# A change to a kernel

A Trainium2 kernel in Tile. Each change is traced through the code before it is run; then its result is given, and at the end why.

## The inputs

From the reference program:

~~~python
D_MODEL = 1024
BATCH = 1
SEQ = 1024
DEPTH = 1
CHUNK = 64
Q_BLOCK = 128
CONV_WIDTH = D_MODEL // 2
CONV_K = 3
DA_HEADS = 4
DA_HEAD_DIM = 64
DA_V_DIM = 2 * DA_HEAD_DIM
DA_QK_WIDTH = 2 * DA_HEADS * DA_HEAD_DIM
DA_V_WIDTH = DA_HEADS * DA_V_DIM
D_FF = 2816
ROPE_THETA = 10000.0
NORM_EPS = 1e-6
LAMBDA_STD = 0.1
IN_SPLITS = [CONV_WIDTH, CONV_WIDTH, CONV_WIDTH, DA_QK_WIDTH, DA_QK_WIDTH, DA_V_WIDTH, D_MODEL, D_MODEL]
IN_WIDTH = sum(IN_SPLITS)
kernel_name = "hybrid_conv_diffattn_macaron_block"
_drawn_inputs = setup_inputs
def setup_inputs(seed: int = 0) -> dict:
    key = jax.random.key(seed)
    ks = jax.random.split(key, 24)
    f32 = jnp.float32
    def w(k, shape, fan_in):
        return jax.random.normal(k, shape, f32) * (fan_in ** -0.5)
    def gain(k, shape):
        return 1.0 + 0.02 * jax.random.normal(k, shape, f32)
    L = DEPTH
    return {
        "x": jax.random.normal(ks[0], (BATCH, SEQ, D_MODEL), f32),
        "norm_ffn1": gain(ks[1], (L, D_MODEL)),
        "ffn1_gate": w(ks[2], (L, D_MODEL, D_FF), D_MODEL),
        "ffn1_up": w(ks[3], (L, D_MODEL, D_FF), D_MODEL),
        "ffn1_down": w(ks[4], (L, D_FF, D_MODEL), D_FF),
        "norm_mix": gain(ks[5], (L, D_MODEL)),
        "w_in": w(ks[6], (L, D_MODEL, IN_WIDTH), D_MODEL),
        "b_gate": 0.01 * jax.random.normal(ks[7], (L, 2 * D_MODEL), f32),
        "conv_w": w(ks[8], (L, CONV_K, CONV_WIDTH), CONV_K),
        "w_conv_out": w(ks[9], (L, CONV_WIDTH, D_MODEL), CONV_WIDTH),
        "lambda_q1": LAMBDA_STD * jax.random.normal(ks[10], (L, DA_HEAD_DIM), f32),
        "lambda_k1": LAMBDA_STD * jax.random.normal(ks[11], (L, DA_HEAD_DIM), f32),
        "lambda_q2": LAMBDA_STD * jax.random.normal(ks[12], (L, DA_HEAD_DIM), f32),
        "lambda_k2": LAMBDA_STD * jax.random.normal(ks[13], (L, DA_HEAD_DIM), f32),
        "subln_g": gain(ks[14], (L, DA_V_DIM)),
        "w_attn_out": w(ks[15], (L, DA_V_WIDTH, D_MODEL), DA_V_WIDTH),
        "w_o": w(ks[16], (L, D_MODEL, D_MODEL), D_MODEL),
        "norm_ffn2": gain(ks[17], (L, D_MODEL)),
        "ffn2_gate": w(ks[18], (L, D_MODEL, D_FF), D_MODEL),
        "ffn2_up": w(ks[19], (L, D_MODEL, D_FF), D_MODEL),
        "ffn2_down": w(ks[20], (L, D_FF, D_MODEL), D_FF),
        "norm_final": gain(ks[21], (D_MODEL,)),
    }
def setup_inputs(seed=0):
    import zlib
    import numpy as np
    out = dict(_drawn_inputs(seed))
    spreads = {}
    factors = {'norm_ffn1': 4.77,
     'b_gate': 26.346,
     'lambda_q1': 200.0,
     'subln_g': 41.768,
     'norm_ffn2': 21.657,
     'norm_final': 20.915,
     'lambda_q2': 43.28,
     'lambda_k2': 8.0}
    for name, (base, spread) in spreads.items():
        noise = np.random.default_rng([zlib.crc32(name.encode()), seed]).standard_normal(out[name].shape)
        drawn = base * np.exp(spread * noise) if base else spread * noise
        out[name] = __import__('jax').numpy.asarray(drawn.astype(out[name].dtype))
    for name, factor in factors.items():
        out[name] = (out[name] * factor).astype(out[name].dtype)
    return out
~~~

## The kernel

This version passes the check below. Parts that the changes do not touch are left out, as marked.

~~~python
import math
from collections import deque
from contextlib import ExitStack
import numpy as np
import concourse.bass as bass
import concourse.tile as tile
from concourse import mybir
from concourse._compat import with_exitstack
from concourse.masks import make_identity
F32 = mybir.dt.float32
F32R = mybir.dt.float32r
AF = mybir.ActivationFunctionType
ALU = mybir.AluOpType
AX = mybir.AxisListType
P = 128
SEQ = 1024
TH = 512
D = 1024
DFF = 2816
NFP = DFF // 256
NWP = 20
EPS = 1e-6
HEADS = 4
LAM_INIT = 0.8 - 0.6 * math.exp(-0.3 * 0)
NEG_BIG = -1.5e38
C_G1, C_GM, C_G2, C_GF = 0, 8, 16, 24
C_BG = 32
C_CW = 48
C_SUB = 60
C_N = 61
ORDER = (2, 1, 7, 6, 4, 5, 3)
A_STEPS = {7: (((0, 0), (0, 0), (1, 0), -1),), 6: (((0, 0), (1, 1), (0, 0), -1),), 5: (((1, 0), (1, 0), (1, 1), 1),)}
A_POST = {6: (((0, 1), (0, 1), (0, 0), -1),)}
A_USE = {1: (0, 0), 2: (0, 1), 3: (0, 1), 4: (1, 1), 5: (1, 0), 6: (0, 0), 7: (0, 0)}
B_STEPS = {7: (((0, 1), (1, 1), (0, 1), -1),), 6: (((0, 0), (0, 1), (0, 0), 1),),
           4: (((1, 0), (1, 0), (0, 0), -1),), 5: (((0, 0), (1, 1), (0, 0), -1),)}
B_USE = {1: (0, 0), 2: (1, 0), 3: (1, 1), 4: (1, 0), 5: (0, 0), 6: (0, 0), 7: (0, 1), 9: (0, 1)}
CHAIN = {2: "z", 1: "x", 7: "w", 6: "x", 4: "w", 5: "x", 3: "x"}
HEADS_OF = (2, 1, 7)
TAKES = {2: (0, 0), 1: (0, 0), 7: (1, 1), 6: (1, 0), 4: (1, 0), 5: (1, 1), 3: (0, 1)}
LAST = {(0, 0): 1, (1, 0): 4, (1, 1): 5, (0, 1): 3}
A_FIRST = {2: (0, 1), 1: (0, 0), 7: (1, 0), 6: (1, 1)}
C_FIRST = {2: (0, 0), 7: (1, 1), 6: (1, 0), 3: (0, 1)}
PLAIN = {(0, 0): 1, (1, 0): 2, (0, 1): 9, (1, 1): 3}
class Operands:
    def __init__(self, k):
        self.k = k
        self.made = {}
        self.left = {}
    def plan(self, i):
        if i in self.left or i in self.made:
            return
        self.left[i] = deque()
        def first():
            self.left[i].extend(self.tiles(i))
        self.left[i].append(None)
        def step():
            l = self.left[i]
            if not l:
                return
            if l[0] is None:
                l.popleft()
                first()
            l.popleft()()
        for _ in range(self.pieces(i)):
            self.k.bg.append(step)
    def get(self, i):
        if i not in self.left and i not in self.made:
            self.plan(i)
        l = self.left[i]
        if l and l[0] is None:
            l.popleft()
            l.extend(self.tiles(i))
        while l:
            l.popleft()()
        return self.made[i]
class Blocks(Operands):
    def __init__(self, k, nk):
        super().__init__(k)
        self.nk = nk
        self.q = [[None, None], [None, None]]
    def pieces(self, i):
        return self.nk
    def tiles(self, i):
        k = self.k
        hi, lo = self.made[i] = (k.t("Q", [P, self.nk, TH], F32R), k.t("Q", [P, self.nk, TH], F32R))
        def one(c):
            for dst, a, b, sign in B_STEPS.get(i, ()):
                d, a, b = (self.q[x][t][:, c, :] for x, t in (dst, a, b))
                k.tt(d, a, b, ALU.add if sign > 0 else ALU.subtract)
            x, t = B_USE[i]
            k.split(self.q[x][t][:, c, :], hi[:, c], lo[:, c], key="b")
        return [lambda c=c: one(c) for c in range(self.nk)]
class Stream(Operands):
    def __init__(self, k, src, chunks):
        super().__init__(k)
        self.src, self.chunks = src, chunks
        self.raw = {}
    def load(self, x):
        i, c = x
        j0, j1 = self.chunks[c]
        r = self.raw[x] = self.k.t("Q", [P, j1 - j0, TH], F32R)
        self.k.nc.sync.dma_start(r.bitcast(F32), self.src[i][:, j0:j1, :])
    def spans(self, x):
        j0, j1 = self.chunks[x[1]]
        return [slice(a, min(a + 2, j1 - j0)) for a in range(0, j1 - j0, 2)]
    def pieces(self, x):
        return len(self.spans(x))
    def tiles(self, x):
        k = self.k
        lo = self.raw.pop(x)
        hi = k.t("Q", list(lo.shape), F32R)
        self.made[x] = hi, lo
        return [lambda s=s: k.split(lo[:, s].bitcast(F32), hi[:, s], lo[:, s], key="b") for s in self.spans(x)]
class K:
    BUFS = {"Q": 19, "A": 4, "F": 4, "C": 10}
    AHEAD = 4
    BG = 4
    HP = 400
    def __init__(self, ctx, tc, io):
        self.tc = tc
        self.nc = tc.nc
        self.io = io
        self.n = 0
        ep = lambda **kw: ctx.enter_context(tc.tile_pool(**kw))
        self.sb = ep(name="sb", bufs=1)
        self.psum = ep(name="psum", bufs=1, space=bass.MemoryType.PSUM)
        self.dram = ep(name="dram", bufs=1, space=bass.MemoryType.DRAM)
        self.acc = {}
        self.queue = deque()
        self.bg = deque()
        self.rot = self.na = 0
        self.halves = deque()
        self.fixed = False
    def t(self, tag, shape, dtype=F32, bufs=None):
        self.n += 1
        return self.sb.tile(shape, dtype, tag=tag, name=f"{tag}_{self.n}", bufs=bufs or self.BUFS.get(tag, 1))
    def C(self, dtype=F32):
        return self.t("C", [P, TH], dtype)
    PS_BUFS = {"ps": 1, "sc": 2, "ot": 1, "at": 2}
    def ps(self, tag="ps"):
        self.n += 1
        w = SEQ if tag == "sc" else TH
        return self.psum.tile([P, w], F32, tag=tag, name=f"{tag}_{self.n}", bufs=self.PS_BUFS[tag])
    def psd(self):
        kind = ("sc", "at", "sc", "ps", "half", "ot", "half", "at")[self.rot % 8]
        self.rot += 1
        if kind == "half":
            return self.halves.popleft()
        r = self.ps(kind)
        if kind == "sc":
            self.halves.append(r[:, TH:])
            return r[:, :TH]
        return r
    def dt(self, name, shape):
        return self.dram.tile(shape, F32, tag=name, name=name)
    def submit(self, prep, run):
        self.queue.append((run, prep()))
        if len(self.queue) > self.AHEAD:
            self.step()
    def step(self):
        run, a = self.queue.popleft()
        run(a)
    def flush(self):
        while self.queue:
            self.step()
        self.rot, self.halves = 0, deque()
    def background(self, n=None):
        for _ in range(min(len(self.bg), n or self.BG)):
            self.bg.popleft()()
    def share(self, key, frac):
        a = self.acc.get(key, 0.0) + frac
        hit = a >= 1.0 - 1e-9
        self.acc[key] = a - 1.0 if hit else a
        return hit
    def tt(self, out, a, b, op, pool=0.0, key="tt"):
        e = self.nc.gpsimd if self.share(key, pool) else self.nc.vector
        e.tensor_tensor(out, a, b, op)
    def split(self, src, hi, lo, hi_act=1.0, lo_pool=0.0, key="s"):
        if self.share(key + "h", hi_act):
            self.nc.scalar.copy(hi, src)
        else:
            self.nc.vector.tensor_copy(hi, src)
        self.tt(lo, src, hi.bitcast(F32), ALU.subtract, lo_pool, key + "l")
    def a_sums(self, steps, get):
        for dst, a, b, sign in steps:
            self.tt(get(*dst), get(*a), get(*b), ALU.add if sign > 0 else ALU.subtract)
    def make_a(self, i, get, nk):
        self.na += 1
        o = self.t("AF"[self.na % 2], [P, 2, nk, P], F32R)
        self.split(get(*A_USE[i]), o[:, 0], o[:, 1], key="a")
        return o
    def mm3(self, ps, a, b, nk, first=True):
        hi, lo = b
        mm = lambda *x, **kw: self.nc.tensor.matmul(*x, skip_group_check=True, **kw)
        for k in range(nk):
            mm(ps, a[:, 0, k], hi[:, k], start=first and k == 0, stop=False)
            mm(ps, a[:, 0, k], lo[:, k], start=False, stop=False)
            mm(ps, a[:, 1, k], hi[:, k], start=False, stop=k == nk - 1)
    def load_raw(self, src):
        r = self.t("Q", [P, 2, 8, P])
        self.nc.sync.dma_start(r, src)
        return r
    def pair_jobs(self, raw, B, done, single=None):
        nc = self.nc
        C, bank = {}, {}
        def job(n, i):
            def prep():
                get = lambda o, k: raw[:, o, 4 * k : 4 * k + 4, :]
                self.a_sums(A_STEPS.get(i, ()), get)
                a = self.make_a(i, get, 4)
                self.a_sums(A_POST.get(i, ()), get)
                return a
            def run(a):
                b = B.get(i)
                if i in HEADS_OF:
                    bank[CHAIN[i]] = self.psd()
                ps = bank[CHAIN[i]]
                self.mm3(ps, a, b, 4, i in HEADS_OF)
                if n + 1 < len(ORDER):
                    B.plan(ORDER[n + 1])
                self.background()
                o, t = TAKES[i]
                if (o, t) not in C and LAST[o, t] == i and single is not None:
                    single(o, t, ps)
                    return
                if (o, t) not in C:
                    C[o, t] = self.C()
                    nc.scalar.copy(C[o, t], ps)
                else:
                    nc.vector.tensor_tensor(C[o, t], C[o, t], ps, ALU.add)
                if LAST[o, t] == i:
                    done(o, t, C[o, t])
            return prep, run
        return [job(n, i) for n, i in enumerate(ORDER)]
    def plain_jobs(self, raws, B, dones):
        made, acc = {}, {}
        def job(x, o, t, n, kk):
            def prep():
                if t == 0:
                    self.na += 1
                    a = made[x, o, kk] = self.t("AF"[self.na % 2], [P, 2, 4, P], F32R)
                    self.split(raws[x][:, o, 4 * kk : 4 * kk + 4, :], a[:, 0], a[:, 1], key="pa")
                return made[x, o, kk]
            def run(a):
                hi, lo = B.get(PLAIN[kk, t])
                if n == 0:
                    acc[x, o, t] = self.psd()
                ps = acc[x, o, t]
                mm = self.nc.tensor.matmul
                for q in range(4):
                    mm(ps, a[:, 0, q], hi[:, q], start=n == q == 0, stop=False)
                    mm(ps, a[:, 0, q], lo[:, q], start=False, stop=False)
                    mm(ps, a[:, 1, q], hi[:, q], start=False, stop=n == 1 and q == 3)
                self.background()
                if n == 1:
                    c = self.C()
                    self.nc.scalar.copy(c, ps)
                    dones[x](o, t, c)
            return prep, run
        return [job(x, o, t, n, kk) for t in range(2) for n, kk in enumerate((t, 1 - t)) for x in range(len(raws)) for o in range(2)]
    def two(self, a, b):
        return [x for ab in zip(a, b) for x in ab]
    def res(self, nks, W, B, key, h, scale, done, ahead=None, pre=None):
        nc = self.nc
        bank = {}
        steps = [(i, c) for i in ORDER for c in range(len(nks))]
        end = len(nks) - 1
        def job(m, i, c, j):
            nk = nks[c]
            get = lambda o, k: W(o, k, c)[:, :nk, j * P : (j + 1) * P]
            both = lambda o, k: W(o, k, c)[:, :nk, j * P : (j + 2) * P]
            def prep():
                if m == 0 and j == 0:
                    B.get(key(i, c))
                if j == 0 and m + 1 < len(steps):
                    B.plan(key(*steps[m + 1]))
                if j % 2 == 0:
                    self.a_sums(A_STEPS.get(i, ()), both)
                a = self.make_a(i, get, nk)
                if j % 2:
                    self.a_sums(A_POST.get(i, ()), lambda o, k: W(o, k, c)[:, :nk, (j - 1) * P : (j + 1) * P])
                return a
            def run(a):
                b = B.get(key(i, c))
                if m == j == 0:
                    self.fixed = True
                if c == 0 and i in HEADS_OF:
                    if CHAIN[i] == "x":
                        if j % 2 == 0:
                            bank["sc"] = self.ps("sc")
                        bank["x", j] = bank["sc"][:, j % 2 * TH : (j % 2 + 1) * TH]
                    else:
                        bank[CHAIN[i], j] = self.ps(("at", "ps", "at", "ot")[j])
                ps = bank[CHAIN[i], j]
                self.mm3(ps, a, b, nk, c == 0 and i in HEADS_OF)
                self.background(2 if i in (2, 1, 7, 6) else None)
                if c < end:
                    return
                o, t = TAKES[i]
                hs = h[o][t][:, j, :]
                nc.vector.scalar_tensor_tensor(hs, ps, scale, hs, ALU.mult, ALU.add)
                if i == 4:
                    done(0, 0, j)
                if LAST[o, t] == i != 1:
                    done(o, t, j)
                if m == len(steps) - 1 and j == 3:
                    self.fixed, self.rot, self.halves = False, 0, deque()
            return prep, run
# ... lines 310 to 318 left out
    def add_square(self, st, t, sq):
        if t not in st:
            st[t] = [sq, 1]
            return
        a = st[t][0]
        if st[t][1] == 1:
            self.nc.vector.scalar_tensor_tensor(a, a, D * EPS / P, sq, ALU.add, ALU.add)
        else:
            self.tt(a, a, sq, ALU.add)
        st[t][1] += 1
    def rstd(self, ps, n, width):
        nc = self.nc
        y = self.C()[:, :width]
        v = self.C()[:, :width]
        nc.scalar.activation(y, ps, AF.Abs_reciprocal_sqrt, scale=1.0 / n)
        nc.vector.scalar_tensor_tensor(v, ps, 0.5 / n, y, ALU.mult, ALU.mult)
        nc.vector.tensor_tensor(v, v, y, ALU.mult)
        nc.vector.scalar_tensor_tensor(v, v, -1.5, y, ALU.add, ALU.mult)
        return v
    def rstd_light(self, ps, n):
        nc = self.nc
        y, v, a = self.C(), self.C(), self.C()
        nc.scalar.activation(y, ps, AF.Abs_reciprocal_sqrt, bias=self.eps, scale=1.0 / n)
        nc.vector.tensor_scalar(v, ps, 0.5 / n, 0.5 * EPS, ALU.mult, ALU.add)
        nc.scalar.activation(a, y, AF.Square)
        nc.gpsimd.tensor_tensor(v, a, v, ALU.mult)
        nc.vector.scalar_tensor_tensor(a, v, -1.5, y, ALU.add, ALU.mult)
        return a
    def setup(self):
        nc = self.nc
        self.cst = self.t("cst", [P, C_N])
        nc.sync.dma_start(self.cst, self.io["consts"])
        self.ones = self.t("ones", [P, P])
        nc.vector.memset(self.ones, 1.0)
        self.eps = self.t("eps", [P, 1])
        nc.vector.memset(self.eps, EPS)
        self.ng = self.t("ng", [P, 32])
        nc.vector.tensor_scalar(self.ng, self.cst[:, 0:32], -1.0, None, ALU.mult)
    def ffn_loads(self, wg, wu):
        return [self.load_raw(wg[0]), self.load_raw(wu[0])]
    def ffn_in(self, raws, B, wg, wu, gd, j0=0):
        nc = self.nc
        for j in range(j0, NFP):
            rg, ru = raws
            G = {}
            def gate_done(o, t, c, G=G):
                G[o, t] = c
                nc.scalar.activation(c, c, AF.Silu)
            def gate_single(o, t, ps, G=G):
                G[o, t] = self.C()
                nc.scalar.activation(G[o, t], ps, AF.Silu)
            def up_done(o, t, c, G=G, j=j):
                self.tt(G[o, t], G[o, t], c, ALU.mult)
                self.finished(G, o, t, gd, j)
            def up_single(o, t, ps, G=G, j=j):
                nc.vector.tensor_tensor(G[o, t], G[o, t], ps, ALU.mult)
                self.finished(G, o, t, gd, j)
# ... lines 376 to 396 left out
    CH = ((0, 3), (3, 7), (7, 11))
    def ffn_out(self, hsrc, gd, wd, done, pre=None):
        nc = self.nc
        h = done.h = [[None, None], [None, None]]
        B = Stream(self, gd, self.CH)
        W = {}
        def ahead(i, c):
            B.load((i, c))
            if i in A_FIRST:
                o, kk = A_FIRST[i]
                j0, j1 = self.CH[c]
                W[o, kk, c] = self.t("Q", [P, j1 - j0, TH])
                nc.sync.dma_start(W[o, kk, c], wd[kk, o, :, j0:j1, :])
            if i in C_FIRST and c == 1:
                o, t = C_FIRST[i]
                h[o][t] = self.t("Q", [P, 4, TH])
                nc.sync.dma_start(h[o][t], hsrc[o][t])
        self.res([b - a for a, b in self.CH], lambda *x: W[x], B, lambda i, c: (i, c), h, 0.5, done, ahead, pre)
    def load_h(self, src):
        h = [[None, None], [None, None]]
        for t in range(2):
            for o in range(2):
                h[o][t] = self.t("Q", [P, 4, TH])
                self.nc.sync.dma_start(h[o][t], src[o][t])
        return h
class Finish:
    def __init__(self, k, gcol, spill):
        self.k, self.gcol, self.spill = k, gcol, spill
        self.h = None
        self.st, self.cnt = {}, {0: 0, 1: 0}
        self.B = Blocks(k, 4)
# ... lines 428 to 446 left out
    def scale(self, t):
        k = self.k
        ps = k.ps() if k.fixed else k.psd()
        with k.tc.high_priority(offset=k.HP):
            k.nc.tensor.matmul(ps, k.ones, self.st[t][0], start=True, stop=True)
            self.r = k.rstd(ps, D, TH)
    def apply(self, t, a, b):
        u = self.B.q[a][t][:, b, :]
        with self.k.tc.high_priority(offset=self.k.HP):
            self.k.tt(u, u, self.r, ALU.mult)
    def after(self, t):
        for i in (1, 2) if t == 0 else (3, 9, 7):
            self.B.plan(i)
class Start:
# ... lines 461 to 464 left out
        raws = [k.t("Q", [P, 2, 8, P]) for _ in range(2)]
        self.st, self.r, self.s, self.A, self.acc, self.G = {}, {}, {}, {}, {}, {}
        self.B = Blocks(k, 4)
        self.B.q = self.h
# ... lines 469 to 483 left out
        self.raws = raws
    WARM = 20
    def gain(self, o, j, neg=False):
        c = C_G1 + 4 * o + j
        return (self.k.ng if neg else self.k.cst)[:, c : c + 1]
    def operand(self, o, t, js):
        nc = self.k.nc
        hi, lo = self.s[o, t]
        for j in js:
            src = self.h[o][t][:, j]
            nc.scalar.activation(hi[:, j], src, AF.Copy, scale=self.gain(o, j))
            nc.vector.scalar_tensor_tensor(lo[:, j], src, self.gain(o, j), hi[:, j].bitcast(F32), ALU.mult, ALU.subtract)
    def squares(self, o, t):
        k, nc = self.k, self.k.nc
        for j in range(4):
            sq = k.C()
            nc.scalar.activation(sq, self.h[o][t][:, j], AF.Square)
            k.add_square(self.st, t, sq)
    def norm(self, t):
        k, nc = self.k, self.k.nc
        ps = self.sc[1][:, :TH] if t == 0 else k.ps("at")
        nc.tensor.matmul(ps, k.ones, self.st[t][0], start=True, stop=True)
        self.r[t] = k.rstd(ps, D, TH)
    def apply(self, t, o):
        for j in range(4):
            u = self.h[o][t][:, j]
            self.k.nc.vector.scalar_tensor_tensor(u, u, self.gain(o, j, True), self.r[t], ALU.mult, ALU.mult)
    def weights(self, x, o, kk):
        k = self.k
        k.na += 1
        a = self.A[x, o, kk] = k.t("AF"[k.na % 2], [P, 2, 4, P], F32R)
        k.split(self.raws[x][:, o, 4 * kk : 4 * kk + 4, :], a[:, 0], a[:, 1], key="pa")
    def mm(self, x, o, t, kk):
        k = self.k
        if kk == 0:
            if t == 1 and x == 0:
                self.acc[x, o] = self.sc[1 - o][:, TH:]
            else:
                self.acc[x, o] = k.ps({(0, 1, 0): "ps", (0, 1, 1): "ot", (1, 1, 1): "ps"}.get((t, x, o), "at"))
        ps, a, (hi, lo) = self.acc[x, o], self.A[x, o, kk], self.s[kk, t]
        for q in range(4):
            for n, (y, z) in enumerate(((0, hi), (0, lo), (1, hi))):
                k.nc.tensor.matmul(ps, a[:, y, q], z[:, q], start=kk == q == n == 0, stop=kk == 1 and q == 3 and n == 2)
    def ev(self, x, o, t):
        k, nc = self.k, self.k.nc
        c = k.C()
        nc.vector.scalar_tensor_tensor(c, self.acc.pop((x, o)), -1.0, self.r[t], ALU.mult, ALU.mult)
        if x == 0:
            nc.scalar.activation(c, c, AF.Silu)
            self.G[o, t] = c
        else:
            g = self.G[o, t]
            k.tt(g, g, c, ALU.mult)
            k.finished(self.G, o, t, self.gd, 0)
    def run(self, load):
        k = self.k
        XO = [(0, 0), (0, 1), (1, 0), (1, 1)]
        B = self.B.get
        self.sc = [k.ps("sc"), k.ps("sc")]
        for _ in range(self.WARM):
            k.nc.tensor.matmul(self.sc[0][:, :P], k.ones, k.ones, start=True, stop=True)
        self.operand(0, 0, (0, 1))
        self.weights(0, 0, 0)
        self.operand(0, 0, (2, 3))
        self.mm(0, 0, 0, 0)
        for x, o in XO[1:]:
            self.weights(x, o, 0)
            self.mm(x, o, 0, 0)
        self.squares(0, 0)
        self.operand(1, 0, range(4))
        for o in range(2):
            self.weights(0, o, 1)
        self.mm(0, 0, 0, 1)
        self.squares(1, 0)
        for o in range(2):
            self.weights(1, o, 1)
        self.operand(0, 1, range(4))
        self.squares(0, 1)
        self.norm(0)
        self.mm(0, 1, 0, 1)
        self.operand(1, 1, range(4))
        self.squares(1, 1)
        raws = load()
        self.mm(1, 0, 0, 1)
        self.ev(0, 0, 0)
        self.ev(0, 1, 0)
        self.mm(1, 1, 0, 1)
        self.ev(1, 0, 0)
        self.ev(1, 1, 0)
        for x, o in XO[:2]:
            self.mm(x, o, 1, 0)
        self.apply(0, 0)
        self.norm(1)
        for x, o in XO[2:]:
            self.mm(x, o, 1, 0)
        B(1)
        self.apply(0, 1)
        self.mm(*XO[0], 1, 1)
        B(2)
        for x, o in XO[1:]:
            self.mm(x, o, 1, 1)
        self.apply(1, 1)
        for x, o in XO:
            self.ev(x, o, 1)
        self.apply(1, 0)
        self.B.plan(7)
        return raws
class FinishMix(Finish):
    def __init__(self, k, gcol, spill):
        super().__init__(k, gcol, spill)
        self.ud = {x: k.dt(f"ud{x[0]}{x[1]}", [P, 4, TH]) for x in ((0, 1),)}
    def apply(self, t, a, b):
        super().apply(t, a, b)
        if (a, t) in self.ud:
            self.k.nc.sync.dma_start(self.ud[a, t][:, b, :], self.B.q[a][t][:, b, :])
class FinishOut(Finish):
    def apply(self, t, a, b):
        super().apply(t, a, b)
        self.k.nc.sync.dma_start(self.k.io["out"][a, t, :, b, :], self.B.q[a][t][:, b, :])
    def after(self, t):
        pass
class Mixer:
    def __init__(self, k):
        self.k = k
        d = k.dt
        self.qk = {(w, p): d(f"qk{w}{p}", [4, 64, SEQ]) for w in "qk" for p in range(2)}
        self.vd = [d(f"vd{h}", [P, SEQ]) for h in range(HEADS)]
        self.yd = [[d(f"yd{a}{t}", [P, 2, TH]) for t in range(2)] for a in range(2)]
        self.od = [[d(f"od{a}{t}", [P, 2, TH]) for t in range(2)] for a in range(2)]
        self.gd = [[d(f"gd{w}{j}", [P, 4, TH]) for j in range(4)] for w in range(2)]
        self.zd = [d(f"zd{j}", [P, SEQ]) for j in range(4)]
    def constants(self):
        k, nc = self.k, self.k.nc
        self.ident = k.t("ident", [P, P])
        make_identity(nc, self.ident)
        mm = k.C()
        nc.gpsimd.memset(mm[:, 0:192], 0.0)
        nc.gpsimd.memset(mm[0:1, 0:64], 1.0)
        nc.gpsimd.memset(mm[0:1, 128:192], NEG_BIG)
        self.mask = k.t("msk", [P, 192], F32R)
        nc.vector.tensor_copy(self.mask, mm[:, 0:192])
        lam = k.C()
        lv = k.C()[:, 0:256]
        nc.sync.dma_start(lv, k.io["lambdas"])
        nc.vector.tensor_tensor(lam[:, 0:64], lv[:, 0:64], lv[:, 64:128], ALU.mult)
        nc.vector.tensor_tensor(lam[:, 64:128], lv[:, 128:192], lv[:, 192:256], ALU.mult)
        ls = k.t("lams", [P, 4])
        nc.vector.tensor_reduce(ls[:, 0:2], lam[:, 0:128].rearrange("p (a b) -> p a b", b=64), AX.X, ALU.add)
        nc.scalar.activation(ls[:, 2:4], ls[:, 0:2], AF.Exp)
        self.nlam = k.t("nlam", [P, 1])
        nc.vector.tensor_tensor(self.nlam, ls[:, 3:4], ls[:, 2:3], ALU.subtract)
        nc.vector.tensor_scalar(self.nlam, self.nlam, LAM_INIT, None, ALU.subtract)
        self.gsub = k.t("gsub", [P, 1])
        nc.vector.tensor_scalar(self.gsub, k.cst[:, C_SUB : C_SUB + 1], -(1.0 - LAM_INIT), None, ALU.mult)
    def rope_done(self, which, p):
        k, nc = self.k, self.k.nc
        X = {}
        def done(o, t, c):
            X[o, t] = c
            if (1 - o, t) not in X:
                return
            x1, x2 = X[0, t], X[1, t]
            cos, sin = self.cs[:, 0, t * TH : (t + 1) * TH], self.cs[:, 1, t * TH : (t + 1) * TH]
            b, d = k.C(), k.C()
            tt = k.tt
            tt(b, x2, sin, ALU.mult)
            tt(d, x1, sin, ALU.mult)
            tt(x1, x1, cos, ALU.mult)
            tt(x2, x2, cos, ALU.mult)
            tt(x1, x1, b, ALU.subtract)
            tt(x2, x2, d, ALU.add)
            dst = self.qk[which, p]
            for hh, x in ((0, x1), (1, x2)):
                for c4 in range(4):
                    nc.sync.dma_start(dst[c4, 32 * hh : 32 * hh + 32, t * TH : (t + 1) * TH], x[32 * c4 : 32 * c4 + 32, :])
        return done
    def v_done(self, p):
        def done(o, t, c):
            self.k.nc.sync.dma_start(self.vd[2 * p + o][:, t * TH : (t + 1) * TH], c)
        return done
    def conv_done(self, j):
        k, nc = self.k, self.k.nc
        X, Z = {}, {}
        def done(o, t, c):
            X[o, t] = c
            if (1 - o, t) not in X:
                return
            z = Z[t] = k.t("C", [P, TH + 2])
            k.tt(z[:, 2:], X[1, t], X[0, t], ALU.mult)
            if len(Z) < 2:
                return
            nc.gpsimd.memset(Z[0][:, 0:2], 0.0)
            nc.vector.tensor_copy(Z[1][:, 0:2], Z[0][:, TH:])
            w = lambda a: k.cst[:, C_CW + 3 * j + a : C_CW + 3 * j + a + 1]
            for th in range(2):
                zc, z = X[0, th], Z[th]
                nc.scalar.mul(zc, z[:, 2:], w(2))
                nc.vector.scalar_tensor_tensor(zc, z[:, 1 : TH + 1], w(1), zc, ALU.mult, ALU.add)
                nc.vector.scalar_tensor_tensor(zc, z[:, 0:TH], w(0), zc, ALU.mult, ALU.add)
                nc.sync.dma_start(self.zd[j][:, th * TH : (th + 1) * TH], zc)
        return done
    def bg_done(self, jp):
        k, nc = self.k, self.k.nc
        def done(o, t, c):
            zc = k.C()
            nc.sync.dma_start(zc, self.zd[2 * jp + o][:, t * TH : (t + 1) * TH])
            k.tt(c, c, zc, ALU.mult)
            nc.sync.dma_start(self.yd[jp][t][:, o, :], c)
        return done
    def gate_bias(self, w, j, o):
        c = C_BG + 8 * w + j + 4 * o
        return self.k.cst[:, c : c + 1]
    def gate_done(self, w, j):
        k, nc = self.k, self.k.nc
        def done(o, t, c):
            if w == 0:
                nc.scalar.activation(c, c, AF.Sigmoid, bias=self.gate_bias(w, j, o))
            nc.sync.dma_start(self.gd[w][j][:, 2 * o + t, :], c)
        return done
    PAIRS = ([("g", 0, j) for j in range(4)]
             + [("k", 0), ("q", 0), ("v", 0), ("k", 1), ("q", 1), ("v", 1)]
             + [("c", 0), ("c", 1), ("b", 0), ("c", 2), ("c", 3), ("b", 1)]
             + [("g", 1, j) for j in range(4)])
    def loads(self):
        k = self.k
        r = [k.load_raw(k.io["w_in"][0]), k.load_raw(k.io["w_in"][1])]
        self.cs = k.t("Q", [P, 2, SEQ])
        k.nc.sync.dma_start(self.cs, k.io["rope"])
        return r
    def done(self, idx):
        pr = self.PAIRS[idx]
        return {"k": lambda: self.rope_done("k", pr[1]), "q": lambda: self.rope_done("q", pr[1]),
                "v": lambda: self.v_done(pr[1]), "c": lambda: self.conv_done(pr[1]),
                "b": lambda: self.bg_done(pr[1]), "g": lambda: self.gate_done(pr[1], pr[2])}[pr[0]]()
    def head(self, h):
        k, nc = self.k, self.k.nc
        p, c0 = h // 2, 2 * (h % 2)
        kst = k.t("Q", [P, 2, SEQ], F32R)
        v = k.t("Q", [P, 2, 8, P], F32R)
        self.kv[h] = (kst, v)
        for s in range(2):
            kds = []
            for a in range(2):
                kd = k.C()
                for r in range(2):
                    nc.sync.dma_start(kd[64 * r : 64 * r + 64, :], self.qk["k", p][c0 + s][:, a * TH : (a + 1) * TH])
                kds.append(kd)
            yield
            for a, kd in enumerate(kds):
                ks = kst[:, s, a * TH : (a + 1) * TH]
                nc.scalar.copy(ks, kd)
                nc.gpsimd.tensor_tensor(ks[64:128], kd[64:128], ks[64:128].bitcast(F32), ALU.subtract)
                yield
        vraws = []
        for a in range(2):
            vraws.append(k.C())
            nc.sync.dma_start(vraws[a], self.vd[h][:, a * TH : (a + 1) * TH])
        yield
        for a, vraw in enumerate(vraws):
            tp = k.ps("at")
            for b in range(4):
                nc.tensor.transpose(tp[:, b * P : (b + 1) * P], vraw[:, b * P : (b + 1) * P], self.ident)
            src = tp.rearrange("p (b n) -> p b n", n=P)
            k.split(src, v[:, 0, 4 * a : 4 * a + 4], v[:, 1, 4 * a : 4 * a + 4], 1.0, 0.0, "v")
            yield
    def load_q(self, h, qp):
        k, nc = self.k, self.k.nc
        p, c0 = h // 2, 2 * (h % 2)
        qraw = k.t("C", [P, 2, 256])
        for r in range(2):
            nc.sync.dma_start(qraw[64 * r : 64 * r + 64], self.qk["q", p][c0 : c0 + 2, :, qp * 256 : (qp + 1) * 256].rearrange("s f n -> f s n"))
        qs = self.qs[h, qp] = k.t("A", [P, 2, 2, 256], F32R)
        yield
        nc.scalar.copy(qs[:, 0], qraw)
        nc.gpsimd.tensor_tensor(qs[:, 1], qraw, qs[:, 0].bitcast(F32), ALU.subtract)
    def score(self, h, qp, qb, s):
        k, nc = self.k, self.k.nc
        qs, kst = self.qs[h, qp], self.kv[h][0]
        n = (2 * qp + qb + 1) * P
        sc = k.ps("sc")
        for a in range(0, n, TH):
            w = min(TH, n - a)
            for hl in range(2):
                nc.tensor.matmul(sc[:, a : a + w], qs[:, hl, s, qb * P : (qb + 1) * P], kst[:, s, a : a + w],
                                 start=hl == 0, stop=hl == 1 and a + w < n)
        nc.tensor.matmul(sc[:, n - 64 : n], self.mask[:, 0:128], self.mask[:, 128:192], start=False, stop=True)
        self.sc[h, qp, qb, s] = sc[:, :n]
    def peak(self, h, qp, qb, s):
        k, nc = self.k, self.k.nc
        sc = self.sc[h, qp, qb, s]
        if s == 0:
            self.e[h, qp, qb] = k.t("Q", [P, 2, SEQ]), k.t("sm", [P, 8], bufs=4)
        sm = self.e[h, qp, qb][1]
        nc.vector.tensor_reduce(sm[:, s : s + 1], sc, AX.X, ALU.max)
    def expo(self, h, qp, qb, s):
        k, nc = self.k, self.k.nc
        sc = self.sc.pop((h, qp, qb, s))
        e, sm = self.e[h, qp, qb]
        nc.scalar.mul(sm[:, 2 + s : 3 + s], sm[:, s : s + 1], -0.125)
        nc.scalar.activation(e[:, s, : sc.shape[1]], sc, AF.Exp, bias=sm[:, 2 + s : 3 + s], scale=0.125, accum_out=sm[:, 4 + s : 5 + s])
    def scaled(self, h, qp, qb):
        k, nc = self.k, self.k.nc
        e, sm = self.e[h, qp, qb]
        n = (2 * qp + qb + 1) * P
        nc.vector.reciprocal(sm[:, 6:7], sm[:, 4:5])
        nc.gpsimd.tensor_scalar(e[:, 0, :n], e[:, 0, :n], sm[:, 6:7], 1.0, ALU.mult, ALU.mult)
    def combine(self, h, qp, qb):
        k, nc = self.k, self.k.nc
        e, sm = self.e[h, qp, qb]
        n = (2 * qp + qb + 1) * P
        nc.vector.reciprocal(sm[:, 7:8], sm[:, 5:6])
        nc.vector.tensor_tensor(sm[:, 7:8], sm[:, 7:8], self.nlam, ALU.mult)
        nc.vector.scalar_tensor_tensor(e[:, 0, :n], e[:, 1, :n], sm[:, 7:8], e[:, 0, :n], ALU.mult, ALU.add)
    def turn(self, h, qp, i):
        k, nc = self.k, self.k.nc
        if i > qp:
            return
        tp = k.ps("at").rearrange("p (b q n) -> p b q n", b=2, q=2)
        for b in range(2):
            for qb in range(2):
                if not (i == qp and b == 1 and qb == 0):
                    e = self.e[h, qp, qb][0]
                    nc.tensor.transpose(tp[:, b, qb], e[:, 0, (2 * i + b) * P : (2 * i + b + 1) * P], self.ident)
        self.tp[h, qp, i] = tp
    def turned(self, h, qp, i):
        k = self.k
        if i > qp:
            return
        tp = self.tp.pop((h, qp, i))
        at = self.at[h, qp, i] = k.t("A", [P, 2, 2, 2, P], F32R)
        if i == qp:
            for b in range(2):
                k.split(tp[:, b, b:], at[:, 0, b, b:], at[:, 1, b, b:], 1.0, 0.0, "at")
            for qb in range(2):
                self.e.pop((h, qp, qb))
        else:
            k.split(tp, at[:, 0], at[:, 1], 1.0, 0.0, "at")
    def av(self, h, qp, i):
        k, nc = self.k, self.k.nc
        if i > qp:
            return
        at = self.at.pop((h, qp, i))
        v = self.kv[h][1]
        if i == 0:
            self.ot[h, qp] = k.ps("ot")[:, :256]
        ot = self.ot[h, qp]
        for b in range(2):
            f = 1 if i == qp and b == 1 else 0
            for m, (x, y) in enumerate(((0, 0), (0, 1), (1, 0))):
                nc.tensor.matmul(ot[:, f * P :], v[:, x, 2 * i + b], at[:, y, b, f:].rearrange("p q n -> p (q n)"),
                                 start=i == 0 and b == 0 and m == 0, stop=i == qp and b == 1 and m == 2)
    def result(self, h, qp):
        k, nc = self.k, self.k.nc
        osb = k.C()[:, :256]
        nc.scalar.activation(osb, self.ot.pop((h, qp)), AF.Copy)
        q0 = (qp % 2) * 256
        nc.sync.dma_start(self.od[h // 2][qp // 2][:, h % 2, q0 : q0 + 256], osb)
    def settle(self):
        if self.ready is not None:
            self.ready()
            self.ready = None
    def attend(self, fill, late):
        self.tp, self.at, self.ot = {}, {}, {}
        units = [(h, qp) for h in range(HEADS) for qp in (range(4) if h % 2 == 0 else range(3, -1, -1))]
        for i, _ in enumerate(self.head(0)):
            if i in self.FIRST:
                fill()
        for _ in self.load_q(*units[0]):
            pass
        empty = iter(())
        nxt = empty
        last = None
        for n in range(len(units) + 2):
            u = units[n] if n < len(units) else None
            p = units[n - 1] if 0 < n <= len(units) else None
            on = lambda f, x, *a: f(*x, *a) if x is not None else None
            ql = self.load_q(*units[n + 1]) if n + 1 < len(units) else empty
            if n % 4 == 1 and n // 4 + 1 < HEADS:
                nxt = self.head(n // 4 + 1)
            next(nxt, None)
            if n >= 13:
                next(late, None)
            next(ql, None)
            on(self.score, u, 0, 0)
            self.settle()
            fill()
            on(self.peak, u, 0, 0)
            on(self.expo, u, 0, 0)
# ... lines 872 to 880 left out
            on(self.scaled, u, 0)
            fill()
            next(nxt, None)
            if n >= 13:
                next(late, None)
            on(self.score, u, 1, 0)
            self.settle()
# ... lines 888 to 916 left out
    def plain(self, idxs, f):
        k, nc = self.k, self.k.nc
        H = {(0, 0): f.B.get(1), (1, 0): f.B.get(2), (1, 1): f.B.get(3)}
# ... lines 920 to 928 left out
        def weights(i, o):
            if i not in raw:
                raw[i] = k.load_raw(k.io["w_in"][i])
            r = []
            for kk in range(2):
                a = k.t("F", [P, 2, 4, P], F32R)
                k.split(raw[i][:, o, 4 * kk : 4 * kk + 4, :], a[:, 0], a[:, 1], 1.0, 0.5, "pw")
                r.append(a)
            return r
# ... lines 938 to 953 left out
                            def ready(ps=ps, o=o, t=t, w=w, j=j):
                                g = k.C()
                                nc.scalar.copy(g, ps)
                                nc.sync.dma_start(self.gd[w][j][:, 2 * o + t, :], g)
# ... lines 958 to 965 left out
    def split_y(self, src):
        k = self.k
        r = k.t("Q", [P, 2, 2, TH], F32R)
        for j in range(2):
            k.split(src[:, j], r[:, 0, j], r[:, 1, j], 0.7, 0.4, "y")
        return r
    def merge(self, w, yq, wsrc, m):
        k, nc = self.k, self.k.nc
        def weights(n, j, o):
            raw = k.t("C", [P, 4, P])
            nc.sync.dma_start(raw, wsrc[j][:, o])
            a = k.t("FA"[n % 2] if w == 1 else "F", [P, 2, 4, P], F32R)
            k.split(raw, a[:, 0], a[:, 1], 1.0, 0.5 if w == 0 else 0.0, "ma")
            return a
        def gates(j, o, t):
            g = k.C()
            nc.sync.dma_start(g, self.gd[w][j][:, 2 * o + t, :])
            if w == 1:
                nc.scalar.activation(g, g, AF.Sigmoid, bias=self.gate_bias(w, j, o))
            return g
# ... lines 986 to 988 left out
        else:
            seq = [(x, t) for t in (1, 0) for x in todo]
        ws = {x: weights(n, *x) for n, x in enumerate(todo[:2])}
        for n, ((j, o), t) in enumerate(seq):
            g = gates(j, o, t)
            a = ws[j, o]
            self.settle()
            ps = k.psd() if self.dense else k.ps()
            c = 0
            for kk in range(4):
# ... lines 999 to 1001 left out
                for x, y in ((0, 0), (0, 1), (1, 0)):
                    nc.tensor.matmul(ps, a[:, x, kk], b[:, y, kk % 2], start=c == 0, stop=c == 11)
                    c += 1
            if len(ws) < 8 and (w == 1 or n % 4 > 1):
                ws[todo[len(ws)]] = weights(len(ws), *todo[len(ws)])
            ms = m[o][t][:, j]
            if w == 0:
                def ready(ms=ms, ps=ps, g=g):
                    nc.scalar.copy(ms, ps)
                    nc.gpsimd.tensor_tensor(ms, ms, g, ALU.mult)
                self.ready = ready
                if self.dense:
                    self.settle()
            else:
                nc.vector.tensor_tensor(g, ps, g, ALU.mult)
                k.tt(ms, ms, g, ALU.add)
            yield
    NPLAIN = 4
    FIRST = (4, 5, 6, 7)
    def run(self, raws, f, load_h, done, pre):
        k, nc, io = self.k, self.k.nc, self.k.io
        B = f.B
        self.kv, self.qs, self.e, self.sc = {}, {}, {}, {}
        self.ready, self.dense = None, False
        raws = list(raws)
        ns = NWP - self.NPLAIN
        def project(jobs):
            for n, (p, r) in enumerate(jobs):
                if n == 2 and len(raws) < ns:
                    raws.append(k.load_raw(io["w_in"][len(raws)]))
                k.submit(p, r)
        project(k.plain_jobs(raws[:2], B, [self.done(0), self.done(1)]))
        for idx in range(2, ns):
            project(k.pair_jobs(raws[idx], B, self.done(idx)))
        k.flush()
        ET = mybir.EngineType
        with k.tc.manual_schedule(engines={ET.PE, ET.DVE, ET.Activation, ET.Pool}):
            m = [[k.t("Q", [P, 4, TH]) for t in range(2)] for a_ in range(2)]
            yq = [[None, None], [None, None]]
            def values():
                for t in range(2):
                    for a in range(2):
                        yq[a][t] = k.t("Q", [P, 2, 2, TH], F32R)
                        y = [k.C(), k.C()]
                        for j in range(2):
                            nc.sync.dma_start(y[j], self.yd[a][t][:, j])
                        yield
                        for j in range(2):
                            k.split(y[j], yq[a][t][:, 0, j], yq[a][t][:, 1, j], 1.0, 1.0, "y")
            oq = [[None, None], [None, None]]
            def normed():
                Y = {}
# ... lines 1054 to 1057 left out
                for t in (1, 0):
# ... lines 1059 to 1061 left out
                    for i in range(4):
                        sq = k.C()
                        nc.scalar.activation(sq, Y[t][:, i], AF.Square)
                        pss.append(k.psd())
                        nc.tensor.matmul(pss[i], k.ones, sq, start=True, stop=True)
                        yield
# ... lines 1068 to 1073 left out
            def filling():
                yield from self.plain(range(ns, NWP), f)
                for _ in late:
                    pass
                yield from self.merge(0, yq, io["w_conv_out"], m)
            late = values()
            fill = filling()
            next(fill)
            self.attend(lambda: next(fill, None), late)
# ... lines 1083 to 1085 left out
        for _ in normed():
            next(fill, None)
            next(fill, None)
        for _ in fill:
            pass
        for _ in self.merge(1, oq, io["w_attn_out"], m):
            pass
        W = {}
# ... lines 1094 to 1096 left out
        done.h = load_h()
# ... lines 1098 to 1101 left out
def block_kernel(ctx, tc, io):
# ... lines 1103 to 1108 left out
    raws = {}
    k.setup()
    ET = mybir.EngineType
# ... lines 1112 to 1127 left out
def _pairs(w, cols):
    kt = w.shape[0] // P
    a = w.reshape(kt, P, -1, P)[:, :, cols]
    a = a.reshape(kt, P, len(cols) // 2, 2, P)
    return np.ascontiguousarray(a.transpose(2, 1, 3, 0, 4))
def _quads(w):
    kt = w.shape[0] // P
    a = w.reshape(2, kt // 2, P, 2, TH)
    return np.ascontiguousarray(a.transpose(0, 3, 2, 1, 4))
def _cols(v):
    return v.reshape(-1, P).T
def _rope():
    p = (10000.0 ** (np.arange(0, 64, 2) / 64.0)).astype(np.float32)
    inv = np.float32(1.0) / p
    ang = (np.arange(SEQ, dtype=np.float32)[:, None] * inv[None, :]).astype(np.float64)
    cos, sin = np.cos(ang).astype(np.float32), np.sin(ang).astype(np.float32)
    return np.stack([np.tile(cos.T, (4, 1)), np.tile(sin.T, (4, 1))], axis=1)
def _w_in(w):
    c = {"xc": 0, "bg": 512, "cg": 1024, "q": 1536, "k": 2048, "v": 2560, "gc": 3072, "ga": 4096}
    tiles = []
# ... lines 1148 to 1160 left out
def kernel(**inputs):
# ... lines 1162 to 1166 left out
    def down(w):
        return _quads(w.reshape(NFP, 2, P, D).transpose(1, 0, 2, 3).reshape(DFF, D))
# ... lines 1169 to 1191 left out
    io = {n: nc.dram_tensor(f"in_{n}", a.shape, F32, kind="ExternalInput").ap() for n, a in arrays.items()}
    io["out"] = nc.dram_tensor("out_0", (2, 2, P, 4, TH), F32, kind="ExternalOutput").ap()
# ... lines 1194 to 1200 left out
~~~

## The check

Each version is built for the chip and then run in the instruction-level simulator with its race detector on. The run must end, and the outputs must be finite and agree with the reference within bounds. A version can fail by a data race, a semaphore race, a deadlock, NaN or inf, wrong values, a read of memory that it has not written, or a refusal by the build. The simulator fills memory that was never written with NaN and refuses most reads of bytes that still belong to an earlier tile. Tile gives a tile its slot at its first write; tiles of one tag take their slots in the order in which the code first writes them, while other ready work may be reordered; a deadlock over slots is found when the kernel is built.

## Change 1, to the kernel above

~~~diff
--- before.py
+++ after.py
@@ -129,6 +129,7 @@
         self.acc = {}
         self.queue = deque()
         self.bg = deque()
+        self.slow = deque()
         self.rot = self.na = 0
         self.halves = deque()
         self.fixed = False
@@ -165,6 +166,9 @@
         while self.queue:
             self.step()
         self.rot, self.halves = 0, deque()
+    def aside(self, n=1):
+        for _ in range(min(len(self.slow), n)):
+            self.slow.popleft()()
     def background(self, n=None):
         for _ in range(min(len(self.bg), n or self.BG)):
             self.bg.popleft()()
@@ -231,6 +235,7 @@
                     nc.vector.tensor_tensor(C[o, t], C[o, t], ps, ALU.add)
                 if LAST[o, t] == i:
                     done(o, t, C[o, t])
+                self.aside()
             return prep, run
         return [job(n, i) for n, i in enumerate(ORDER)]
     def plain_jobs(self, raws, B, dones):
@@ -611,7 +616,7 @@
         self.yd = [[d(f"yd{a}{t}", [P, 2, TH]) for t in range(2)] for a in range(2)]
         self.od = [[d(f"od{a}{t}", [P, 2, TH]) for t in range(2)] for a in range(2)]
         self.gd = [[d(f"gd{w}{j}", [P, 4, TH]) for j in range(4)] for w in range(2)]
-        self.zd = [d(f"zd{j}", [P, SEQ]) for j in range(4)]
+        self.bd = [[d(f"bd{a}{t}", [P, 2, TH]) for t in range(2)] for a in range(2)]
     def constants(self):
         k, nc = self.k, self.k.nc
         self.ident = k.t("ident", [P, P])
@@ -646,16 +651,19 @@
             cos, sin = self.cs[:, 0, t * TH : (t + 1) * TH], self.cs[:, 1, t * TH : (t + 1) * TH]
             b, d = k.C(), k.C()
             tt = k.tt
-            tt(b, x2, sin, ALU.mult)
-            tt(d, x1, sin, ALU.mult)
-            tt(x1, x1, cos, ALU.mult)
-            tt(x2, x2, cos, ALU.mult)
-            tt(x1, x1, b, ALU.subtract)
-            tt(x2, x2, d, ALU.add)
             dst = self.qk[which, p]
-            for hh, x in ((0, x1), (1, x2)):
-                for c4 in range(4):
-                    nc.sync.dma_start(dst[c4, 32 * hh : 32 * hh + 32, t * TH : (t + 1) * TH], x[32 * c4 : 32 * c4 + 32, :])
+            def products():
+                tt(b, x2, sin, ALU.mult)
+                tt(d, x1, sin, ALU.mult)
+                tt(x1, x1, cos, ALU.mult)
+            def sums():
+                tt(x2, x2, cos, ALU.mult)
+                tt(x1, x1, b, ALU.subtract)
+                tt(x2, x2, d, ALU.add)
+                for hh, x in ((0, x1), (1, x2)):
+                    for c4 in range(4):
+                        nc.sync.dma_start(dst[c4, 32 * hh : 32 * hh + 32, t * TH : (t + 1) * TH], x[32 * c4 : 32 * c4 + 32, :])
+            k.slow.extend((products, sums))
         return done
     def v_done(self, p):
         def done(o, t, c):
@@ -675,20 +683,22 @@
             nc.gpsimd.memset(Z[0][:, 0:2], 0.0)
             nc.vector.tensor_copy(Z[1][:, 0:2], Z[0][:, TH:])
             w = lambda a: k.cst[:, C_CW + 3 * j + a : C_CW + 3 * j + a + 1]
-            for th in range(2):
-                zc, z = X[0, th], Z[th]
+            def half(th):
+                zc, z, b = X[0, th], Z[th], k.C()
+                nc.sync.dma_start(b, self.bd[j // 2][th][:, j % 2])
                 nc.scalar.mul(zc, z[:, 2:], w(2))
                 nc.vector.scalar_tensor_tensor(zc, z[:, 1 : TH + 1], w(1), zc, ALU.mult, ALU.add)
                 nc.vector.scalar_tensor_tensor(zc, z[:, 0:TH], w(0), zc, ALU.mult, ALU.add)
-                nc.sync.dma_start(self.zd[j][:, th * TH : (th + 1) * TH], zc)
+                def gated():
+                    k.tt(zc, zc, b, ALU.mult)
+                    nc.sync.dma_start(self.yd[j // 2][th][:, j % 2], zc)
+                k.slow.appendleft(gated)
+            k.slow.extend((lambda: half(0), lambda: half(1)))
         return done
     def bg_done(self, jp):
         k, nc = self.k, self.k.nc
         def done(o, t, c):
-            zc = k.C()
-            nc.sync.dma_start(zc, self.zd[2 * jp + o][:, t * TH : (t + 1) * TH])
-            k.tt(c, c, zc, ALU.mult)
-            nc.sync.dma_start(self.yd[jp][t][:, o, :], c)
+            nc.sync.dma_start(self.bd[jp][t][:, o, :], c)
         return done
     def gate_bias(self, w, j, o):
         c = C_BG + 8 * w + j + 4 * o
@@ -701,15 +711,12 @@
             nc.sync.dma_start(self.gd[w][j][:, 2 * o + t, :], c)
         return done
     PAIRS = ([("g", 0, j) for j in range(4)]
-             + [("k", 0), ("q", 0), ("v", 0), ("k", 1), ("q", 1), ("v", 1)]
-             + [("c", 0), ("c", 1), ("b", 0), ("c", 2), ("c", 3), ("b", 1)]
+             + [("b", 0), ("k", 0), ("v", 0), ("q", 0), ("b", 1), ("k", 1), ("v", 1), ("q", 1)]
+             + [("c", j) for j in range(4)]
              + [("g", 1, j) for j in range(4)])
     def loads(self):
         k = self.k
-        r = [k.load_raw(k.io["w_in"][0]), k.load_raw(k.io["w_in"][1])]
-        self.cs = k.t("Q", [P, 2, SEQ])
-        k.nc.sync.dma_start(self.cs, k.io["rope"])
-        return r
+        return [k.load_raw(k.io["w_in"][0]), k.load_raw(k.io["w_in"][1])]
     def done(self, idx):
         pr = self.PAIRS[idx]
         return {"k": lambda: self.rope_done("k", pr[1]), "q": lambda: self.rope_done("q", pr[1]),
@@ -740,7 +747,7 @@
             nc.sync.dma_start(vraws[a], self.vd[h][:, a * TH : (a + 1) * TH])
         yield
         for a, vraw in enumerate(vraws):
-            tp = k.ps("at")
+            tp = k.ps("at") if h else k.psd()
             for b in range(4):
                 nc.tensor.transpose(tp[:, b * P : (b + 1) * P], vraw[:, b * P : (b + 1) * P], self.ident)
             src = tp.rearrange("p (b n) -> p b n", n=P)
@@ -845,9 +852,8 @@
     def attend(self, fill, late):
         self.tp, self.at, self.ot = {}, {}, {}
         units = [(h, qp) for h in range(HEADS) for qp in (range(4) if h % 2 == 0 else range(3, -1, -1))]
-        for i, _ in enumerate(self.head(0)):
-            if i in self.FIRST:
-                fill()
+        for _ in self.first:
+            fill()
         for _ in self.load_q(*units[0]):
             pass
         empty = iter(())
@@ -1017,7 +1023,6 @@
                 k.tt(ms, ms, g, ALU.add)
             yield
     NPLAIN = 4
-    FIRST = (4, 5, 6, 7)
     def run(self, raws, f, load_h, done, pre):
         k, nc, io = self.k, self.k.nc, self.k.io
         B = f.B
@@ -1027,15 +1032,24 @@
         ns = NWP - self.NPLAIN
         def project(jobs):
             for n, (p, r) in enumerate(jobs):
-                if n == 2 and len(raws) < ns:
+                if n in (2, 4) and len(raws) < ns:
                     raws.append(k.load_raw(io["w_in"][len(raws)]))
                 k.submit(p, r)
         project(k.plain_jobs(raws[:2], B, [self.done(0), self.done(1)]))
-        for idx in range(2, ns):
-            project(k.pair_jobs(raws[idx], B, self.done(idx)))
-        k.flush()
+        doubles = lambda idx: project(k.two(*(k.pair_jobs(raws[i], B, self.done(i)) for i in (idx, idx + 1))))
+        doubles(2)
         ET = mybir.EngineType
         with k.tc.manual_schedule(engines={ET.PE, ET.DVE, ET.Activation, ET.Pool}):
+            self.first = self.head(0)
+            for idx in range(4, ns, 2):
+                if idx == 4:
+                    self.cs = k.t("Q", [P, 2, SEQ])
+                    nc.sync.dma_start(self.cs, io["rope"])
+                if idx == ns - 4:
+                    k.slow.extend([lambda: next(self.first, None)] * 7)
+                doubles(idx)
+            k.flush()
+            k.aside(100)
             m = [[k.t("Q", [P, 4, TH]) for t in range(2)] for a_ in range(2)]
             yq = [[None, None], [None, None]]
             def values():
~~~

### Trace

1. Hunks in order.
 - `K.slow` is added, a deque; `aside(n)` pops thunks from it.
 - `pair_jobs.run` calls `self.aside()` after `done`.
 - DRAM `zd` is replaced by `bd{a}{t}`, [P,2,512].
 - `rope_done`: the arithmetic becomes two thunks, `products` and `sums`, on `slow`. Tag C.
 - `conv_done`: `half(0)` and `half(1)` go on `slow`. Each takes a C tile `b`, reads `bd`, and puts `gated` in front. `gated` writes `yd`.
 - `bg_done` only stores to `bd`.
 - `PAIRS` is reordered; `loads` no longer makes `cs`.
 - `head` uses `psd()` for h == 0; `attend` iterates `self.first`; `FIRST` is gone.
 - `project` loads raws at n in (2, 4); pairs go two at a time by `doubles`. From index 4 on they run inside `manual_schedule` for PE, DVE, Activation and Pool. Seven `next(self.first)` thunks are queued at idx 12.

2. Names and DRAM order. Who writes `bd` before `half` reads it? b0 is index 4 and b1 is index 8; the conv pairs are 12 to 15, so `bd[0]` and `bd[1]` are stored first. `yd[j//2][th][:, j%2]` matches the old `yd[jp][t][:, o]` with j = 2·jp+o. `qk["k",0]` comes from index 5 and `vd[0]` from index 6, both before `head(0)`. `cs` is loaded before the first rope work. The packing order of `w_in` lies in `_w_in`, whose deciding lines are left out.

3. Late binding. `products` and `sums` close over the locals of one `done` call, and so do `b, d`. `half` closes over `X`, `Z`, `w`, `j` of one `conv_done`; `gated` over the locals of one `half`. The values are the intended ones. Aliasing of `zc` with `X[0, th]` is safe: the product for `z` has already read it.

4. PSUM. A double calls `psd()` six times, for 2A, 2B, 1A, 1B, 7A, 7B. From rot 0: sc, at, sc, ps, half, ot. The next double takes half, at, sc, at, sc, ps; each reused slot's earlier readers precede it in the code. The third takes half, ot, half, at, sc, at, with the same result. The two halves of an `sc` tile are different 2 KiB banks, so `start` clears only its own, as the Trainium skill's "PSUM — Partial Sum Buffer" states. Nothing fails here.

5. Q, 19 slots. In doubles(2), set 5 is first written in the run of 4A, after the prep of 3A. Live then are 7 sets (14), q00 and q11 (2), and raws 3, 4, 5: 19 in total, which fits. Before that, set 4 meets 12 + 3 + 4 = 19, since q01 is dead after set 6. At idx 4: 14 + raws 4, 5 + `cs` = 17, and 19 with raws 6 and 7. In doubles(12): 14 + `cs` + raws 12, 13, 14 + `kst` = 19, then raw 15 would be the 20th. Does that block? It is a load on sync, which is not among the manual engines. It waits for `cs`, whose last reader is a `sums` before anything that needs raw 15. Q therefore holds.

6. C, 10 slots, rope doubles. In b0/k0, the largest count is at 4B: B00, B10, A11, B11, b, d = 6. Small.

7. Where do the head thunks land? After doubles(10) submits 14 jobs, 10 have run, through 4B; `slow` = [sums]. Then seven thunks h1..h7 are appended. Runs: 5A takes sums, 5B h1, 3A h2, 3B h3 (with products and sums of q1, t=1 appended at the end). In doubles(12): 2A h4, 2B h5, 1A h6, 1B h7, 7A products, 7B sums. `head` yields after the kd loads, then twice, for each s, so y1..y6; h7 advances to y7, which loads both `vraws`. These two C tiles are read only by the transposes after y7, and those run in `attend`, after `k.flush()` and `k.aside(100)`. So v0 and v1 occupy C through all conv work.

8. C in doubles(12), A = c0 and B = c1, by last access in code order.
 - After 1B: q1's X11 and X01, A00, B00, v0, v1 = 6.
 - 7A: A11 makes 7; products adds b, d: 9.
 - 7B: B11 makes 10, just fitting; sums frees four: 6.
 - 6A, 6B: A10, B10: 8.
 - 4A: Z0A makes 9, A10 is freed: 8. 4B likewise: 8.
 - The eight are A00, B00, A11, B11, Z0A, Z0B, v0, v1. 5A and 5B add none.

9. Run of 3A. `C[o, t] = self.C()` gives A01: 9. `done` writes Z1A: 10, then A11 is finished: 9. `aside` runs `half(0)` of c0: `b` is loaded, 10; Z0A is finished: 9. `gated` is put in front, not run. Live: A00 (as `zc`), b, A01, Z1A, B00, B11, Z0B, v0, v1.

10. Run of 3B. `nc.scalar.copy(C[o, t], ps)` first writes B01: 10. Then `done(o, t, C[o, t])` reaches `k.tt(z[:, 2:], X[1, t], X[0, t], ALU.mult)`, the first write of Z1B, an eleventh tile. Could any of the ten be free already? A00 and b wait for `gated`, which is popped only by the `self.aside()` behind this `done`. A01 and Z1A wait for `half(1)` of c0. B11 and B01 are inputs of this very product. B00 and Z0B wait for c1's halves; Z0B is also read by the copy into `Z[1][:, 0:2]`, later. v0 and v1 wait for `attend`. None is released by earlier code.

11. Could a reordering save it? `gated` is a `k.tt` with pool 0.0, so it is a DVE instruction, as is the Z1B product. Both stand inside `manual_schedule` with DVE listed, so DVE keeps written order: the product waits for a slot, and every release lies behind it. The transposes for v0 and v1 come later still on PE, behind doubles(14), whose C tiles must follow Z1B in the tag's order. The cycle is closed. It would open only if the listed engines could be reordered, which the name argues against.

12. Remaining places. `psd()` in `head(0)` follows `flush`, which resets `rot`; its interplay with `plain` is partly left out. `gpsimd` in `head` touches SBUF only, as the skill's "GPSIMD Engine Reference" requires.

13. Weighing. Values, DRAM order, PSUM and Q hold on the printed lines. The C tag needs 11 slots against 10 in the run of job 3 of c1, in an in-order stretch. The forecast is a slot deadlock, found when the kernel is built; the unseen `_w_in` order would matter only after that.

Verdict before the run: it deadlocks (chance of passing: 14 in 100).

### Result

The version deadlocked.

~~~text
DeadlockException: Deadlock detected!
Tile C_819_6917 (needed by I-6918, InstTensorTensor from kernel.py::182) is waiting for a slot of tag 'C' of pool 'sb' (bufs=10); all of that tag's slots are held by C_786_6648, C_791_6673, C_796_6717, C_797_6719, C_802_6757, C_810_6840, C_814_6889, C_815_6891, C_816_6895, C_818_6915.
If the tiles on a line above must be live at the same time, raise bufs= for their tag or give some of them another tag.
  line 1208, in kernel: with tile.TileContext(nc, schedule_with_timeline_sim=True) as tc:
~~~

## Trying a fix

Step 10 found it: `C_819_6917` is Z1B, needed by the `k.tt` product I-6918 while ten `C` tiles hold bufs=10. Thunk seven holds both `vraws`, so they must load after the conv drain. That drain also mends: `aside(100)` counts three thunks once, stranding later `gated` calls.

~~~diff
--- before.py
+++ after.py
@@ -168,6 +168,7 @@
         self.rot, self.halves = 0, deque()
     def aside(self, n=1):
-        for _ in range(min(len(self.slow), n)):
+        while self.slow and n > 0:
             self.slow.popleft()()
+            n -= 1
     def background(self, n=None):
         for _ in range(min(len(self.bg), n or self.BG)):
@@ -1047,8 +1048,9 @@
                     nc.sync.dma_start(self.cs, io["rope"])
                 if idx == ns - 4:
-                    k.slow.extend([lambda: next(self.first, None)] * 7)
+                    k.slow.extend([lambda: next(self.first, None)] * 6)
                 doubles(idx)
             k.flush()
             k.aside(100)
+            next(self.first, None)
             m = [[k.t("Q", [P, 4, TH]) for t in range(2)] for a_ in range(2)]
             yq = [[None, None], [None, None]]
~~~

Without v0 and v1 the product in 3B is the ninth `C` tile, and `gated` behind it frees two; doubles(14) also peaks at nine. The drain now runs all six remaining thunks, so all of `yd` is written before `values` reads it. `attend` still makes the same two fills. The open risk is the PSUM rotation: `psd()` in `head(0)` may leave a half of `sc` for later, which rests on left-out lines. Chance of passing: 71 in 100.

The patched version passed the check.

The run confirms that ten `C` slots suffice once the `vraws` load after the drain, and that the hidden lines tolerate `psd()` in `head(0)`. It was not run on a chip. The patch cures the fault. It gives up the overlap of the seventh step of `head(0)` with the conv jobs. The `aside` hunk, tested only with the others, also mends a stranded `half(1)`, not just `gated` calls. `background` counts once too, but its printed thunks append nothing.

## Why change 1 failed

A tile keeps its slot until its last use, and on an engine that keeps written order a first write cannot wait for a slot that later code on that engine frees. Before the change no `vraws` were loaded during the conv jobs, and each conv half ran inside `done`, without `b`.

A drain has a rule too: a loop whose count is fixed at the start leaves one thunk waiting for each thunk that is pushed while it runs. By the printed lines, three thunks would wait after `k.flush()`. The drain would run `half(1)` of pair 14, its `gated` and `half(0)` of pair 15. The `gated` of that half and `half(1)` of pair 15 would be left, so neither `th` of pair 15's `yd` would be written before `values` reads it. No run showed that fault alone.

On a chip. The build stops while the instructions are being ordered, so no program exists and nothing reaches a chip.

The trace in hindsight. The forecast was right and by the real cause. Steps 8 to 10 decided it, and step 7's placing of h7 after 1B fits the message. Step 4's start "From rot 0" does not fit. Between C_797 and C_802 lie two preps, pair 12's (1, 1) tile and only one fresh PSUM tile for jobs 7A and 7B, so one of them took a "half". Rot 0 at `doubles(2)` would give both a fresh tile in `doubles(12)`. The slot cycle does not depend on this.

The result settles step 11's reliance on the name `manual_schedule`: the build did not reorder its way out. Building stopped first, but the patched version leaves `PAIRS` and `psd()` in `head(0)` as they were and passes, which settles step 2's open point on `_w_in` and step 12's on `plain`. The trace took `k.aside(100)` for a full drain and did not count the thunks that `half` puts in front, so step 13's finding that the values hold on the printed lines was false.

To carry over. When a change defers work to thunks popped after each job and interleaves two tile-hungry pairs under a fixed engine order, count the live tiles of the tag at every first write, including tiles loaded early by another thunk. Check that each release is emitted before the write that needs it, and that the final drain also runs thunks that other thunks push.
